# A change to a kernel

A Trainium2 kernel in raw Bass. Each change is traced through the code before it is run; then its result is given, and at the end why.

## The inputs

From the reference program:

~~~python
D_MODEL = 1024
BATCH = 1
SEQ = 1024
DEPTH = 2
DEC_BATCH = 8
DEC_SEQ = 4
PAST_LEN = 8192
PAGE_SIZE = 128
HEAD_DIM = 64
A_HEADS = 8
A_KV_HEADS = 2
CMP_LEN = 32
CMP_STRIDE = 16
CMP_HID = 128
SEL_BLOCK = 64
N_SEL = 16
SWA_WIN = 512
B_HEADS = 4
DILATIONS = ((128, 1), (512, 4), (2048, 16))
C_HEADS = 16
C_KV_HEADS = 4
NUM_BUCKETS = 32
MAX_DISTANCE = 2048
Q_BLOCK = 128
RMS_EPS = 1e-6
NEG = -1e30
TINY = 1e-30
FORCE = 1e9
N_EVEN = (DEPTH + 1) // 2
N_ODD = DEPTH // 2
A_WIDTH = A_HEADS * HEAD_DIM
B_WIDTH = B_HEADS * HEAD_DIM
C_WIDTH = C_HEADS * HEAD_DIM
KV_A = A_KV_HEADS * HEAD_DIM
KV_C = C_KV_HEADS * HEAD_DIM
BIAS_HEADS = A_HEADS + len(DILATIONS) * B_HEADS
EVEN_SIZES = (A_WIDTH, 2 * KV_A, 2 * KV_A, 2 * KV_A, 3 * A_HEADS, A_WIDTH) + (3 * B_WIDTH,) * len(DILATIONS) + (B_WIDTH,)
ODD_SIZES = (C_WIDTH, KV_C, KV_C, C_HEADS, C_WIDTH)
EVEN_IN = sum(EVEN_SIZES)
ODD_IN = sum(ODD_SIZES)
F32 = jnp.float32
kernel_name = 'nsa_dilated_fox_hybrid_step'
def setup_inputs(seed: int = 0) -> dict:
    key = jax.random.key(seed)
    keys = iter(jax.random.split(key, 32))
    n_pages = PAST_LEN // PAGE_SIZE
    n_pool = (5 * DEC_BATCH * n_pages + 3) // 4
    def nrm(shape, scale=1.0):
        return scale * jax.random.normal(next(keys), shape, F32)
    page_table = jax.random.permutation(next(keys), n_pool)[:DEC_BATCH * n_pages].reshape(DEC_BATCH, n_pages).astype(jnp.int32)
    return {
        'x_prompt': nrm((BATCH, SEQ, D_MODEL)),
        'x_sample': nrm((DEC_BATCH, DEC_SEQ, D_MODEL)),
        'cache_nsa': nrm((N_EVEN, n_pool, PAGE_SIZE, 4, A_KV_HEADS, HEAD_DIM)),
        'cache_nsa_win': nrm((N_EVEN, DEC_BATCH, min(SWA_WIN, PAST_LEN), 2, A_KV_HEADS, HEAD_DIM)),
        'cache_dil_w128': nrm((N_EVEN, DEC_BATCH, min(DILATIONS[0][0], PAST_LEN), 2, B_HEADS, HEAD_DIM)),
        'cache_dil_w512': nrm((N_EVEN, DEC_BATCH, min(DILATIONS[1][0], PAST_LEN), 2, B_HEADS, HEAD_DIM)),
        'cache_dil_w2048': nrm((N_EVEN, DEC_BATCH, min(DILATIONS[2][0], PAST_LEN), 2, B_HEADS, HEAD_DIM)),
        'cache_fox': nrm((N_ODD, n_pool, PAGE_SIZE, 2, C_KV_HEADS, HEAD_DIM)),
        'cache_fox_logf': jax.nn.log_sigmoid(2.0 + nrm((N_ODD, n_pool, PAGE_SIZE, C_HEADS))),
        'page_table': page_table,
        'rel_bias': nrm((NUM_BUCKETS, BIAS_HEADS), 0.5),
        'norm_e': 1.0 + nrm((N_EVEN, D_MODEL), 0.05),
        'w_in_e': nrm((N_EVEN, D_MODEL, EVEN_IN), D_MODEL ** -0.5),
        'cmp_pe': nrm((N_EVEN, 2, CMP_LEN, HEAD_DIM), 0.1),
        'cmp_w1': nrm((N_EVEN, 2, CMP_LEN * HEAD_DIM, CMP_HID), (CMP_LEN * HEAD_DIM) ** -0.5),
        'cmp_w2': nrm((N_EVEN, 2, CMP_HID, HEAD_DIM), CMP_HID ** -0.5),
        'w_out_e': nrm((N_EVEN, A_WIDTH + B_WIDTH, D_MODEL), (A_WIDTH + B_WIDTH) ** -0.5),
        'norm_o': 1.0 + nrm((N_ODD, D_MODEL), 0.05),
        'w_in_o': nrm((N_ODD, D_MODEL, ODD_IN), D_MODEL ** -0.5),
        'b_f': 2.0 + nrm((N_ODD, C_HEADS), 0.1),
        'w_out_o': nrm((N_ODD, C_WIDTH, D_MODEL), C_WIDTH ** -0.5),
        'norm_f': 1.0 + nrm((D_MODEL,), 0.05),
    }
def setup_inputs(seed=0):
    import zlib
    import numpy as np
    out = dict(_drawn_inputs(seed))
    spreads = {}
    factors = {'cache_nsa': 3.221, 'cmp_pe': 4.245}
    for name, (base, spread) in spreads.items():
        noise = np.random.default_rng([zlib.crc32(name.encode()), seed]).standard_normal(out[name].shape)
        drawn = base * np.exp(spread * noise) if base else spread * noise
        out[name] = jnp.asarray(drawn.astype(out[name].dtype))
    for name, factor in factors.items():
        out[name] = (out[name] * factor).astype(out[name].dtype)
    return out
~~~

## The kernel

This version passes the check below. Parts that the changes do not touch are left out, as marked.

~~~python
import math
from contextlib import ExitStack, contextmanager
import numpy as np
import concourse.bass as bass
from concourse import mybir
F32 = mybir.dt.float32
ALU = mybir.AluOpType
ACT = mybir.ActivationFunctionType
AX = mybir.AxisListType
ds = bass.ds
D_MODEL = 1024
SEQ = 1024
DEC_BATCH = 8
# ... lines 14 to 21 left out
CMP_LEN, CMP_STRIDE, CMP_HID = 32, 16, 128
# ... lines 23 to 27 left out
N_TOK = DEC_BATCH * DEC_SEQ
N_ALL = SEQ + N_TOK
TILES = SEQ // 128
BIAS_HEADS = A_HEADS + 3 * B_HEADS
N_PAGES = PAST // PAGE
N_POOL = (5 * DEC_BATCH * N_PAGES + 3) // 4
SCALE = HD ** -0.5
QA, KCMP, VCMP, KSEL, VSEL, KWIN, VWIN, GA, ZA, B0 = 0, 512, 640, 768, 896, 1024, 1152, 1280, 1304, 1816
# ... lines 36 to 40 left out
CMP_OUT = [(8 * N_PAGES - 1), (SEQ // CMP_STRIDE - 1)]
# ... lines 42 to 110 left out
    def sem(n):
        held.append(nc.alloc_semaphore(f"{name}_{n}"))
        return held[-1]
# ... lines 114 to 117 left out
    for src, dst in ((E.cache_nsa_win, E.o_win_sample), (E.cache_dil_w128, E.o_dil0_sample), (E.cache_dil_w512, E.o_dil1_sample),
                     (E.cache_dil_w2048, E.o_dil2_sample)):
# ... lines 120 to 122 left out
def project(nc, E, name, sources, gain, weights, out, width, chunks, tail, with_chunk=None):
    KT = D_MODEL // 128
    with ExitStack() as s:
        sb = lambda n, sh: s.enter_context(nc.sbuf_tensor(f"{name}_{n}", sh, F32))
        sem = s.enter_context(signals(nc, name))
        PS = E.PS
        xT = sb("xT", [128, KT, N_ALL])
# ... lines 130 to 136 left out
        x_in, x_free, sumsq, mean, root, normed, turned, xt_done = map(sem, (
            "x_in", "x_free", "sumsq", "mean", "root", "normed", "turned", "xt_done"))
        w_free, prod, evac, g_in, junk = map(sem, ("w_free", "prod", "evac", "g_in", "junk"))
        w_in = [sem("w_in0"), sem("w_in1")]
        stored = [sem(f"stored{t}") for t in range(TILES + 1)]
# ... lines 142 to 149 left out
                def body(i, n):
                    sp.wait_ge(x_free, i + 1)
                    sp.dma_start(x[0:n, :], sources(i, n)).then_inc(x_in, 16)
# ... lines 153 to 155 left out
                def body(i, n):
                    act.wait_ge(x_in, 16 * i + 16)
                    nc.scalar.activation(sq[0:n, :], x[0:n, :], ACT.Square, accum_out=st[0:n, 0:1]).then_inc(sumsq, 1)
                    act.wait_ge(mean, i + 1)
                    nc.scalar.activation(st[0:n, 2:3], st[0:n, 1:2], ACT.Sqrt).then_inc(root, 1)
# ... lines 161 to 179 left out
                def body(i, n):
                    pe.wait_ge(normed, i + 1)
                    pe.sem_inc(junk, 1)
                    for k in range(KT):
                        last = nc.tensor.transpose(PS[:, k * n:(k + 1) * n], xn[0:n, k * 128:(k + 1) * 128], E.ident[0:n, 0:n])
                    last.then_inc(turned, 1)
# ... lines 186 to 199 left out
                def body(c, c2, half, n):
                    sp.wait_ge(w_free, c + 1)
                    sp.dma_start(w[:, half, :, 0:n],
                                 weights[:, ds(c * width, n)].rearrange("(k p) n -> p k n", p=128)).then_inc(w_in[half], 16)
                    if with_chunk and n == width:
                        with_chunk(sp, E, c)
# ... lines 206 to 227 left out
                def body(c, c2, half, n):
                    for t in range(TILES + 1):
                        dve.wait_ge(prod, c * (TILES + 1) + t + 1)
                        dve.sem_inc(junk, 1)
                        dve.wait_ge(stored[t], c * 16 + 16)
                        bank = (half * (TILES + 1) + t) % 6
                        nc.vector.tensor_copy(o[0:size(t), t, 0:n], PS[0:size(t), bank * 512:bank * 512 + n]).then_inc(evac, 1)
# ... lines 235 to 239 left out
                def body(c, c2, half, n):
                    for t in range(TILES + 1):
                        act.wait_ge(evac, c * (TILES + 1) + t + 7)
                        act.dma_start(out[t * 128:t * 128 + size(t), ds(c * width, n)], o[0:size(t), t, 0:n]).then_inc(stored[t], 16)
# ... lines 244 to 246 left out
def make_bias_rows(nc, E):
    kinds = [(0, 0, 8), (1, 0, 8), (2, 8, 4), (3, 12, 4), (4, 16, 4)]
    n = 1152
    with ExitStack() as s:
        sb = lambda nm, sh: s.enter_context(nc.sbuf_tensor(f"rows_{nm}", sh, F32))
# ... lines 252 to 254 left out
        cmp_b = sb("cmp", [128, 8, 120])
        sem = s.enter_context(signals(nc, "rows"))
        loaded, prod, copied, stored = map(sem, ("loaded", "prod", "copied", "stored"))
        cuts = [(0, 512), (512, 1024), (1024, n)]
        with nc.Block() as block:
            @block.sync
            def _(sp):
# ... lines 262 to 264 left out
                at = 0
# ... lines 266 to 292 left out
def prompt_pairs(nc, E, name, pairs):
    NPAIR = len(pairs)
    with ExitStack() as s:
        sb = lambda n, sh: s.enter_context(nc.sbuf_tensor(f"{name}_{n}", sh, F32))
        sem = s.enter_context(signals(nc, name))
        PS = E.PS
# ... lines 299 to 305 left out
        S = sb("S", [128, 4, 2, 1024])
# ... lines 307 to 312 left out
        (score, s_free, limit, prob, turned, value, oT_ok, fin_mm, fin_ok, stored, junk, prep_mm, prep_ok, masked, rd_ok) = map(sem, (
            "score", "s_free", "limit", "prob", "turned", "value", "oT_ok", "fin_mm", "fin_ok", "stored", "junk", "prep_mm", "prep_ok",
            "masked", "rd_ok"))
        copied = [sem("copied0"), sem("copied1")]
# ... lines 317 to 323 left out
        units, unit_at = [], []
# ... lines 325 to 365 left out
        def groups(i):
            per = -(-count[i] // 4)
# ... lines 368 to 370 left out
        def prep_slots(p, n):
# ... lines 372 to 375 left out
            at = 2 * n if n < twice else n + twice
            return [x for x in [at] if x < total_], [at + 1] if n < twice else []
        with nc.Block() as block:
            @block.sync
            def _(sp):
                def load(p):
# ... lines 382 to 452 left out
            def _(pe):
                def hold(signal, value_):
                    if value_ > 0:
                        pe.wait_ge(signal, value_)
                        pe.sem_inc(junk, 1)
# ... lines 458 to 461 left out
                def prepare(p, j):
# ... lines 463 to 477 left out
                    else:
                        h, c, w = x
                        hold(b_in[u], 16 * 2 * (p // 2 + 1))
                        at = c - (1024 - width[p])
# ... lines 482 to 496 left out
                def turn(i):
                    p, n = steps[i]
                    kw = KW[p]
                    at = -1
                    for g, h, j0, nb in groups(i):
                        if h != at:
                            hold(prob, 2 * i + h + 1)
                            at = h
# ... lines 505 to 526 left out
                def finish(p, half):
                    bank6()
                    done["fin"] += 1
                    hold(oT_ok, 2 * p + half + 1)
                    for i in range(4):
                        last = nc.tensor.transpose(PS[:, PREP + 128 * i:PREP + 128 * i + 128], oT[:, half, 128 * i:128 * i + 128], E.ident[:])
                    last.then_inc(fin_mm, 1)
# ... lines 534 to 555 left out
            def _(dve):
                V = nc.vector
                def hold(signal, value_):
                    if value_ > 0:
                        dve.wait_ge(signal, value_)
                        dve.sem_inc(junk, 1)
# ... lines 562 to 607 left out
                def copies(i):
                    p, n = steps[i]
                    for g, h, j0, nb in groups(i):
                        if g % 2:
                            dve.wait_ge(turned, g + 1)
                            V.tensor_copy(pT[0:KW[p], i % 2, h, 128 * j0:128 * (j0 + nb)], t_at(g, KW[p], 0, 128 * nb)).then_inc(copied[1], 1)
                def finish(p, half):
                    u = p % 2
                    x = o[:, u, 4 * half:4 * half + 4]
                    hold(fin_mm, 2 * p + half + 1)
                    V.tensor_scalar(rd[:], x[:, :, :, HD + 1], TINY, None, ALU.max)
                    dve.drain()
                    V.reciprocal(rd[:], rd[:])
                    dve.drain()
                    V.tensor_tensor(x[:, :, :, 0:HD], PS[:, PREP:PREP + 512].rearrange("p (n h d) -> p n h d", n=4, h=2),
                                    rd[:].unsqueeze(3).to_broadcast([128, 4, 2, HD]), ALU.mult).then_inc(fin_ok, 1)
# ... lines 624 to 635 left out
            def _(act):
                def prepare(p, j):
# ... lines 638 to 643 left out
                    if kind == "q":
                        nc.scalar.activation(qT[:, u, 512 * x:512 * x + 512], PS[:, PREP:PREP + 512], ACT.Copy, scale=SCALE).then_inc(prep_ok, 1)
# ... lines 646 to 651 left out
                def probs(i):
                    p, n = steps[i]
                    act.wait_ge(limit, i + 1)
                    for h in range(2):
                        x = S[:, i % 4, h, 0:length[i]]
                        nc.scalar.activation(x, x, ACT.Exp, bias=st[:, i % 4, h:h + 1], accum_out=o[:, p % 2, n, h, HD + 1:HD + 2]).then_inc(prob, 1)
                def copies(i):
                    p, n = steps[i]
                    for g, h, j0, nb in groups(i):
                        if g % 2 == 0:
                            act.wait_ge(turned, g + 1)
                            nc.scalar.activation(pT[0:KW[p], i % 2, h, 128 * j0:128 * (j0 + nb)], t_at(g, KW[p], 0, 128 * nb), ACT.Copy).then_inc(copied[0], 1)
# ... lines 664 to 673 left out
                for i, (p, n) in enumerate(steps):
                    early, late = prep_slots(p + 1, n)
                    copies(i)
# ... lines 677 to 680 left out
                    if n == 4:
                        half_out(p, 0)
                    if p and n == 0:
                        half_out(p - 1, 1)
# ... lines 685 to 861 stand in the diff
    CT = P * C
    W = P * 128
    GT = sum(halves)
    new = new_kv is not None
# ... lines 866 to 868 left out
    with ExitStack() as s:
        sb = lambda n, sh: s.enter_context(nc.sbuf_tensor(f"{name}_{n}", sh, F32))
        sem = s.enter_context(signals(nc, name))
        PS = E.PS
        q_rows = sb("q_rows", [N_TOK, H * HD])
        q_pairs = sb("q_pairs", [N_TOK, P, R, 2 * HD])
        q = sb("q", [128, P, DEC_BATCH, C])
# ... lines 876 to 879 left out
        S = sb("S", [128, NT, CT])
# ... lines 881 to 900 left out
        (q_in, q_paired, q_turned, q_copied, zeroed, oh_in, oh_free, bias_mm, bias_ok, b_in, b_free, new_in, new_free, v_new_in, v_new_free,
         mx_ok, mx_T, diag_ok, m_all, shifted, expd, sums, den, o_ok, oT_ok, oT_in, o_done, stored, step_ok, sel_in, sel_mm, sel_free,
         pn_ok, ranked, sel_out, junk) = map(sem, (
# ... lines 904 to 906 left out
        k_in, k_free, v_in, v_free, k_turned, k_copied, scored, s_free = (
            [sem(f"{n}{j}") for j in range(NH)] for n in
            ("k_in", "k_free", "v_in", "v_free", "k_turned", "k_copied", "scored", "s_free"))
        uses = [NG + (new and j == 0) for j in range(NH)]
        def groups(eng, body, peel=False):
# ... lines 912 to 992 left out
        with nc.Block() as block:
# ... lines 994 to 1006 left out
                    def body(g, last):
                        for j in range(NH):
                            sp.wait_ge(k_free[j], b * NG + g + 1)
                            sp.sem_inc(junk, 1)
                            load_k(sp, b, g, j, kb[j], k_in[j])
# ... lines 1012 to 1019 left out
                    def body(g, last):
                        for j in range(NH):
                            pool.wait_ge(v_free[j], b * NG + g + 1)
                            pool.sem_inc(junk, 1)
                            load_v(pool, b, g, j, vb[j], v_in[j])
                    groups(pool, body)
            @block.tensor
            def _(pe):
                def hold(signal, value):
                    pe.wait_ge(signal, value)
                    pe.sem_inc(junk, 1)
# ... lines 1031 to 1037 left out
                with pe.Fori(0, DEC_BATCH) as b:
                    def turn(j, buf, n):
                        for i in range(n):
                            for p in range(P):
                                last = nc.tensor.transpose(PS[:, kt_bank(j) + (p * n + i) * 128:kt_bank(j) + (p * n + i) * 128 + 128],
                                                           buf[:, i, p * 128:p * 128 + 128], E.ident[:])
                        last.then_inc(k_turned[j], 1)
# ... lines 1045 to 1058 left out
                    def body(g, last):
                        for j in range(NH):
                            hold(k_in[j], 16 * loads[j] * (b * NG + g + 1))
                            turn(j, kb[j], halves[j])
                            pe.drain().then_inc(k_free[j], 1)
                        for j in range(NH):
                            score(j, halves[j], b * uses[j] + (new and j == 0) + g)
# ... lines 1066 to 1101 left out
                    def body(g, last):
                        for j in range(NH):
                            hold(v_in[j], 16 * loads[j] * (b * NG + g + 1))
                            value(vb[j], halves[j], new + g * GT + sum(halves[:j]), not new and j == 0, last and j == NH - 1)
                            pe.drain().then_inc(v_free[j], 1)
# ... lines 1107 to 1112 left out
                def hold(signal, value):
                    dve.wait_ge(signal, value)
                    dve.sem_inc(junk, 1)
# ... lines 1116 to 1138 left out
                    def body(g, last):
                        for j in range(NH):
                            use = b * uses[j] + (new and j == 0) + g
                            tile = g * GT + sum(halves[:j])
                            take_fox(j, halves[j], tile, use) if fox else take(j, halves[j], new + tile, use)
# ... lines 1144 to 1220 left out
                    def body(g, last):
                        for j in range(NH):
                            copy(j, halves[j], b * uses[j] + (new and j == 0) + g)
# ... lines 1224 to 1234 left out
def paged_attention(nc, E, name, src, q0, P, R, new_kv, pool, column, bias, out, select=None):
# ... lines 1236 to 1238 left out
    W = P * 128
    H = 2 * P * R
    UP = 4
    GP = 8
# ... lines 1243 to 1249 left out
    with ExitStack() as s:
        sb = lambda n, sh: s.enter_context(nc.sbuf_tensor(f"{name}_{n}", sh, F32))
        sem = s.enter_context(signals(nc, name))
        PS = E.PS
# ... lines 1254 to 1258 left out
        S = sb("S", [128, NT, CT])
# ... lines 1260 to 1347 left out
        kv = sb("kv", [128, N_PAGES, 2 * W])
        with nc.Block() as block:
            @block.sync
            def _(sp):
                with sp.Fori(0, DEC_BATCH) as b:
# ... lines 1353 to 1362 left out
                    for g in range(GROUPS):
                        sp.wait_ge(kv_free[g], b + 1)
                        sp.sem_inc(junk, 1)
                        _, pages = nc.values_load_multi_w_load_instructions(E.page_table[ds(b, 1), g * GP:(g + 1) * GP], engines=(sp.engine,),
                                                                            min_val=0, max_val=N_POOL - 1)
# ... lines 1368 to 1379 left out
            def _(pe):
                def hold(signal, value):
                    pe.wait_ge(signal, value)
                    pe.sem_inc(junk, 1)
# ... lines 1384 to 1388 left out
                with pe.Fori(0, DEC_BATCH) as b:
                    def turn(u):
                        n = UP if u else 1
                        if u % 2 == 1:
                            hold(kv_in[(u - 1) // 2], 16 * GP * (b + 1))
                        for i in range(n):
                            x = kv[:, (u - 1) * UP + i, :] if u else new[:]
                            for p in range(P):
                                a = (u % 2) * 1024 + (p * n + i) * 128
                                last = nc.tensor.transpose(PS[:, a:a + 128], x[:, p * 128:p * 128 + 128], E.ident[:])
                        last.then_inc(k_turned, 1)
# ... lines 1400 to 1456 left out
            def _(dve):
                V = nc.vector
                def hold(signal, value):
                    dve.wait_ge(signal, value)
                    dve.sem_inc(junk, 1)
# ... lines 1462 to 1465 left out
                with dve.Fori(0, DEC_BATCH) as b:
# ... lines 1467 to 1516 left out
                    V.tensor_scalar(diag[0:CT, :], E.ident[0:CT, 0:CT], m[:, 1:2], None, ALU.mult).then_inc(diag_ok, 1)
# ... lines 1518 to 1550 left out
                    dve.wait_ge(stored, 16 * (b + 1))
                    dve.sem_inc(junk, 1)
            @block.scalar
            def _(act):
                with act.Fori(0, DEC_BATCH) as b:
# ... lines 1556 to 1558 left out
                        nc.scalar.activation(kT[:, u % 2, :, 0:n * 128],
                                             PS[:, (u % 2) * 1024:(u % 2) * 1024 + P * n * 128].rearrange("d (p k) -> d p k", p=P), ACT.Copy).then_inc(k_copied, 1)
                    for g in range(GROUPS + 1):
                        t, n = (1 + (g - 1) * GP, GP) if g else (0, 1)
                        act.wait_ge(shifted, (GROUPS + 1) * b + g + 1)
# ... lines 1564 to 1584 stand in the diff
    sample_attention(nc, E, "s_cmp", E.HE, QA, 1, 4, None, 1, [4],
                     loader(lambda b: E.kc_s[b].rearrange("(i p) w -> p i w", p=128)),
                     loader(lambda b: E.vc_s[b].rearrange("(i p) w -> p i w", p=128)), [1],
                     ("table", E.c_oh_cmp, 0), E.OA[0], rank=True)
    pool = E.cache_nsa[0].rearrange("n p x g d -> n p (x g d)")
    paged_attention(nc, E, "s_sel", E.HE, QA, 1, 4, (KSEL, VSEL), pool, 256, ("table", E.c_oh_sel, 0), E.OA[1], select=E.select)
    cw = E.cache_nsa_win[0].rearrange("b (i p) x g d -> x b p i (g d)", p=128)
    sample_attention(nc, E, "s_win", E.HE, QA, 1, 4, (KWIN, VWIN), 1, [4],
                     loader(lambda b: cw[0][b]), loader(lambda b: cw[1][b]), [1], ("table", E.c_oh_win, 0), E.OA[2])
    for g, (w, dil) in enumerate(DILATIONS):
# ... lines 1595 to 1603 left out
def gates(nc, E):
    HPB = 8
    with ExitStack() as s:
        sb = lambda n, sh, d=F32: s.enter_context(nc.sbuf_tensor(f"gates_{n}", sh, d))
        sem = s.enter_context(signals(nc, "gates"))
        PS = E.PS
# ... lines 1610 to 1612 left out
        upto, after, seq_upto = sb("upto", [128, 128]), sb("after", [128, 128]), sb("seq_upto", [N_TOK, N_TOK])
# ... lines 1614 to 1620 left out
        (cin, zeroed, absd, exp_ok, one_ok, ln_ok, lf_ok, sums, c_ok, turned, neg_ok, out, l_in, l_free, l_turned, lt_ok, summed,
         d_ok, stored, junk, dma_ok, table_in) = map(sem, (
# ... lines 1623 to 1625 left out
        with nc.Block() as block:
            @block.sync
            def _(sp):
                for n in range(TILES):
                    sp.dma_start(f[:, n, :], E.HO[n * 128:n * 128 + 128, FC:ZC]).then_inc(cin, 16)
                sp.wait_ge(zeroed, 1)
# ... lines 1632 to 1643 left out
                for op, os_, c, w, n in rows:
                    sp.dma_start(op.rearrange("a b t x g d -> (a b t) (x g d)"), E.HE[SEQ - n:SEQ, c:c + w]).then_inc(out, 16)
                    v = os_.rearrange("a b t x g d -> (a b) t (x g d)")
                    T = v.shape[1]
                    sp.dma_start(v[:, T - DEC_SEQ:T, :], E.HE[SEQ:N_ALL, c:c + w].rearrange("(b t) w -> b t w", t=DEC_SEQ)).then_inc(out, 16)
# ... lines 1649 to 1741 left out
def mix(nc, E, name, even, weights, x_of, out_of, gain):
    KT = weights.shape[0] // 128
    WZ = KT * 128
    with ExitStack() as s:
        sb = lambda n, sh: s.enter_context(nc.sbuf_tensor(f"{name}_{n}", sh, F32))
        sem = s.enter_context(signals(nc, name))
        PS = E.PS
# ... lines 1749 to 1762 left out
        (w_in, exp_ok, mx_ok, wexp, mixed_ok, turned, mT_ok, prod, y_ok, sumsq, mean, root, stored, junk, ez_free) = map(sem, (
            "w_in", "exp_ok", "mx_ok", "wexp", "mixed_ok", "turned", "mT_ok", "prod", "y_ok", "sumsq", "mean", "root", "stored", "junk", "ez_free"))
# ... lines 1765 to 1771 left out
        with nc.Block() as block:
# ... lines 1773 to 1822 left out
            def _(dve):
# ... lines 1824 to 1828 left out
                def silu(n, h):
# ... lines 1830 to 1896 left out
            def _(pe):
# ... lines 1898 to 1910 left out
                pe.wait_ge(w_in, 16 if even else 32)
                tiles(pe, body)
def load_constants(nc, E, s):
    sb = lambda n, sh: s.enter_context(nc.sbuf_tensor(n, sh, F32))
    E.PS = s.enter_context(nc.psum_tensor("PS", [128, 4096], F32))
    E.ident, E.flip, E.causal, E.same_half = (sb(n, [128, 128]) for n in ("ident", "flip", "causal", "same_half"))
    E.tabx = sb("tabx", [33, BIAS_HEADS])
    E.ones = sb("ones", [128, 128])
    E.halves = sb("halves", [2, 128])
    E.spread = sb("spread", [8, 128])
    E.group_of = sb("group_of", [64, 4])
    E.half_of = sb("half_of", [64, 4])
    E.c_all = sb("c_all", [128, TILES, C_HEADS])
    cin, table = s.enter_context(nc.semaphore("constants_in")), s.enter_context(nc.semaphore("table_in"))
    E.states = s.enter_context(nc.semaphore("states"))
# ... lines 1926 to 1941 left out
    E.HE, E.HO = dram("HE", (N_ALL, EVEN_IN)), dram("HO", (N_ALL, ODD_IN))
    E.rows = dram("bias_rows", (29, 1152))
    E.cmp_rows = dram("cmp_rows", (8, 128, 120))
    E.kc_p, E.vc_p = dram("kc_p", (CMP_OUT[1] + 1, 128)), dram("vc_p", (CMP_OUT[1] + 1, 128))
    E.kc_s, E.vc_s = dram("kc_s", (DEC_BATCH, CMP_OUT[0] + 1, 128)), dram("vc_s", (DEC_BATCH, CMP_OUT[0] + 1, 128))
    E.decay = dram("decay", (DEC_BATCH, 128, C_HEADS * N_PAGES))
    E.new_bias = dram("new_bias", (N_TOK, C_HEADS * 4))
    E.neg_c = dram("neg_c", (C_HEADS, SEQ))
    E.OA = [dram(f"OA{i}", (N_ALL, A_HEADS * OW)) for i in range(3)]
    E.OB = [dram(f"OB{i}", (N_ALL, B_HEADS * OW)) for i in range(3)]
    E.OC = dram("OC", (N_ALL, C_HEADS * OW))
    E.select = dram("select", (DEC_BATCH, 8, 2 * N_PAGES))
    E.H1 = dram("H1", (N_ALL, D_MODEL))
def pair(kind, src, q, k, v, out, o, bias, first, kv, shared, order=1):
    return dict(kind=kind, src=src, q=q, k=k, v=v, out=out, o=o, bias=bias, first=first, kv=kv, shared=shared, order=order)
def even_pairs(E):
    pairs = []
    for name, kind, k0, v0, out, bias, first in (("cmp", "cmp", 0, 0, E.OA[0], 0, lambda n: n),
                                                 ("win", "rows", KWIN, VWIN, E.OA[2], 0, lambda n: max(0, n - 4)),
                                                 ("sel", "rows", KSEL, VSEL, E.OA[1], 8, lambda n: 0)):
# ... lines 1962 to 1964 left out
    for g, (kind, first, order) in enumerate((("rows", lambda n: max(0, n - 1), 1), ("rows", lambda n: n - n % 2, 4), ("halves", lambda n: n, 16))):
        at = B0 + 768 * g
        for x in range(B_HEADS // 2):
            c = at + 128 * x
            pairs.append(pair(kind, E.HE, c, c + 256, c + 512, E.OB[g], 2 * x * OW, 16 + 4 * g + 2 * x, first, (g, x), False, order))
    return pairs
# ... lines 1971 to 1973 left out
def program(nc, E):
    with ExitStack() as s:
        scratch(nc, E)
        load_constants(nc, E, s)
        make_bias_rows(nc, E)
        rows = lambda ap: ap.rearrange("a t d -> (a t) d")
        either = lambda p, q: lambda i, n: rows(p)[ds(i * 128, n), :] if n == 128 else rows(q)
# ... lines 1981 to 1987 stand in the diff
        project(nc, E, "odd", h1, E.norm_o, E.w_in_o[0], E.HO, 368, 7, 0)
        gates(nc, E)
        prompt_pairs(nc, E, "fox", odd_pairs(E))
        pool = E.cache_fox[0].rearrange("n p x g d -> n p (x g d)")
        paged_attention(nc, E, "s_fox", E.HO, QC, 2, 4, (KC, VC), pool, 0, ("fox",), E.OC)
        mix(nc, E, "out_o", False, E.w_out_o[0], h1, either(E.o_y_prompt, E.o_y_sample), E.norm_f.unsqueeze(0))
        with nc.Block() as block:
            @block.sync
            def _(sp):
                sp.wait_ge(E.states, 16 * 4 * DEC_BATCH)
_INS = ["x_prompt", "x_sample", "cache_nsa", "cache_nsa_win", "cache_dil_w128", "cache_dil_w512", "cache_dil_w2048",
        "cache_fox", "cache_fox_logf", "page_table", "rel_bias", "norm_e", "w_in_e", "cmp_pe", "cmp_w1", "cmp_w2",
        "w_out_e", "norm_o", "w_in_o", "b_f", "w_out_o", "norm_f"]
_OUTS = [
    ("y_prompt", (1, SEQ, D_MODEL)), ("y_sample", (DEC_BATCH, DEC_SEQ, D_MODEL)),
# ... lines 2003 to 2014 left out
    E, arrays = Env(), {}
# ... lines 2016 to 2018 left out
        E.__dict__[name] = nc.dram_tensor(f"in_{name}", a.shape, mybir.dt.from_np(a.dtype), kind="ExternalInput").ap()
# ... lines 2020 to 2028 left out
~~~

## The check

Each version is built for the chip and then run in the instruction-level simulator with its race detector on. The run must end, and the outputs must be finite and agree with the reference within bounds. A version can fail by a data race, a semaphore race, a deadlock, NaN or inf, wrong values, a read of memory that it has not written, or a refusal by the build. The simulator fills memory that was never written with NaN and refuses most reads of bytes that still belong to an earlier tile.

## Change 1, to the kernel above

~~~diff
--- before.py
+++ after.py
@@ -685,177 +685,243 @@
                     for j in late:
                         prepare(p + 1, j)
                 half_out(NPAIR - 1, 1)
-def compress(nc, E, name, NB, pair_tiles, load, loads, out_k, out_v):
-    per = min(8, pair_tiles)
-    GR = pair_tiles // per
-    NCH = pair_tiles * 16
-    NK = NCH - 1
-    VT = -(-NCH // 128)
-    KR = min(128, NCH)
-    EV = 2 * GR
-    w = per * 128
+def compress(nc, E, name):
+    SLOTS = 5
+    units = [(None, 0, 1, CMP_OUT[1])] + [(b, h, 4, 255 + h) for b in range(DEC_BATCH) for h in range(2)]
+    NU = len(units)
+    first_group = [sum(x[2] for x in units[:u]) for u in range(NU + 1)]
+    source = [(u, q) for u in range(NU) for q in range(units[u][2])]
+    n_dma = [4 if units[u][0] is None else 8 for u, q in source]
+    landed = lambda n: 16 * sum(n_dma[x] for x in range(n + 1) if x % SLOTS == n % SLOTS)
+    chunks = lambda u: 64 * units[u][2]
+    start = lambda u: 0 if units[u][1] else 1
+    pages_of = E.cache_nsa[0].rearrange("n p x g d -> n p (x g d)")
     with ExitStack() as s:
         sb = lambda n, sh: s.enter_context(nc.sbuf_tensor(f"{name}_{n}", sh, F32))
         sem = s.enter_context(signals(nc, name))
         PS = E.PS
-        pairs = sb("pairs", [128, GR, per, 2, 256])
-        xT = sb("xT", [128, 2, 2, 8, NCH])
+        pairs = sb("pairs", [128, SLOTS, 4, 2, 256])
+        xT = sb("xT", [128, 2, 2, 2, 8, 257])
         w1 = sb("w1", [128, 2, 16, CMP_HID])
         w2 = sb("w2", [CMP_HID, 2, HD])
         pe_rows, pe_T = sb("pe_rows", [32, 128]), sb("pe_T", [128, 32])
-        pb, npb = sb("pb", [128, 2]), sb("npb", [128, 2])
-        ex, xb = sb("ex", [128, NCH]), sb("xb", [128, NCH])
-        hid = sb("hid", [128, 2, 2, NCH])
-        res = sb("res", [128, 2, VT, 128])
-        (w_in, ready, out_ok, hidden, expd, h_free, silu, made, res_free, stored, junk, setup) = map(sem, (
-            "w_in", "ready", "out_ok", "hidden", "expd", "h_free", "silu", "made", "res_free", "stored", "junk", "setup"))
-        turned, copied = ([sem(f"{n}{l}") for l in range(2)] for n in ("turned", "copied"))
-        p_in = [sem(f"p_in{g}") for g in range(GR)]
-        p_free = [sem(f"p_free{g}") for g in range(GR)]
-        def loop(eng, body):
-            if NB == 1:
-                body(0)
-            else:
-                with eng.Fori(0, NB) as b:
-                    body(b)
-        def copy_turned(eng, b, e, l):
-            kv, gr = e // GR, e % GR
-            eng.wait_ge(turned[l], EV * b + e + 1)
+        pb, hb = sb("pb", [128, 2]), sb("hb", [128, 2])
+        th, xb = sb("th", [128, 2, 2, 256]), sb("xb", [128, 2, 2, 256])
+        hid = sb("hid", [128, 2, 2, 256])
+        res = sb("res", [128, 2, 2, 2, 128])
+        zero = sb("zero", [DEC_BATCH, 128])
+        (w_in, ready, setup, turned, hidden, tanh_ok, x_ok, silu, out_mm, made, junk, zeroed) = map(sem, (
+            "w_in", "ready", "setup", "turned", "hidden", "tanh_ok", "x_ok", "silu", "out_mm", "made", "junk", "zeroed"))
+        copied = [sem(f"copied{l}") for l in range(2)]
+        p_in = [sem(f"p_in{x}") for x in range(SLOTS)]
+        stored = [sem(f"stored{x}") for x in range(2)]
+        zero_out = sem("zero_out")
+        def t_bank(k, l):
+            return 1024 * (k % 2) + 512 * l
+        def copy_turned(eng, u, q, kv, l):
+            k = 2 * (first_group[u] + q) + kv
+            eng.wait_ge(turned, k + 1)
             for g in range(2):
-                dst = xT[64 * l:64 * l + 64, kv, g, :, gr * per * 16:(gr + 1) * per * 16]
-                x = PS[64 * g:64 * g + 64, l * 1024:l * 1024 + w].rearrange("p (n l) -> p l n", l=8)
+                dst = xT[64 * l:64 * l + 64, u % 2, kv, g, :, 1 + 64 * q:65 + 64 * q]
+                x = PS[64 * g:64 * g + 64, t_bank(k, l):t_bank(k, l) + 512].rearrange("p (n l) -> p l n", l=8)
                 last = nc.vector.tensor_copy(dst, x) if l else nc.scalar.activation(dst, x, ACT.Copy)
             last.then_inc(copied[l], 1)
+        def hidden_ps(x, w):
+            v = PS[:, 2048 + 512 * (x % 2):2560 + 512 * (x % 2)].rearrange("p (g n) -> p g n", g=2)
+            return v[:, :, 0:w]
         with nc.Block() as block:
             @block.sync
             def _(sp):
                 sp.dma_start(w1[:], E.cmp_w1[0].rearrange("k (c p) h -> p k c h", p=128)).then_inc(w_in, 16)
                 sp.dma_start(w2[:], E.cmp_w2[0].rearrange("k h d -> h k d")).then_inc(w_in, 16)
                 sp.dma_start(pe_rows[:], E.cmp_pe[0].rearrange("k (c l) d -> (k c) (l d)", l=2)).then_inc(w_in, 16)
-                def body(b):
-                    for g in range(GR):
-                        sp.wait_ge(p_free[g], b + 1)
-                        sp.sem_inc(junk, 1)
-                        load(sp, b, g, pairs[:, g], p_in[g])
-                loop(sp, body)
+                for n, (u, q) in enumerate(source):
+                    b, h = units[u][0], units[u][1]
+                    x = n % SLOTS
+                    if n >= SLOTS:
+                        sp.wait_ge(turned, 2 * (n - SLOTS) + 2)
+                    if b is None:
+                        for i in range(4):
+                            sp.dma_start(pairs[:, x, i], E.HE[256 * i:256 * i + 256, KCMP:KCMP + 256].rearrange("(p l) w -> p l w", l=2)).then_inc(p_in[x], 16)
+                    else:
+                        at = 32 * h + 8 * q
+                        _, pages = nc.values_load_multi_w_load_instructions(E.page_table[b:b + 1, at:at + 8], engines=(sp.engine,),
+                                                                            min_val=0, max_val=N_POOL - 1)
+                        for i in range(8):
+                            sp.dma_start(pairs[64 * (i % 2):64 * (i % 2) + 64, x, i // 2],
+                                         pages_of[ds(pages[i], 1), :, 0:256].rearrange("x (p l) w -> (x p) l w", l=2)).then_inc(p_in[x], 16)
             @block.gpsimd
             def _(pool):
-                def body(b):
-                    pool.wait_ge(made, 2 * (b + 1))
-                    pool.sem_inc(junk, 1)
-                    for kv, out in enumerate((out_k, out_v)):
-                        o = out(b).rearrange("(i p) w -> p i w", p=KR)
-                        pool.dma_start(o, res[0:KR, kv]).then_inc(stored, 16)
-                    pool.wait_ge(stored, 32 * (b + 1))
-                    pool.sem_inc(res_free, 1)
-                loop(pool, body)
+                nc.gpsimd.memset(zero[:], 0.0).then_inc(zeroed, 1)
+                pool.wait_ge(zeroed, 1)
+                for o in (E.kc_s, E.vc_s):
+                    pool.dma_start(o[:, CMP_OUT[0]], zero[:]).then_inc(zero_out, 16)
+                for u, (b, h, _, NK) in enumerate(units):
+                    for kv in range(2):
+                        pool.wait_ge(made, 2 * u + kv + 1)
+                        dst = (E.kc_p, E.vc_p)[kv] if b is None else (E.kc_s, E.vc_s)[kv][b]
+                        at = 255 * h
+                        for i in range(2):
+                            n = min(128, NK - 128 * i)
+                            if n > 0:
+                                pool.dma_start(dst[at + 128 * i:at + 128 * i + n], res[0:n, u % 2, kv, i]).then_inc(stored[u % 2], 16)
+                pool.wait_ge(zero_out, 32)
+                for x in range(2):
+                    pool.wait_ge(stored[x], sum(32 if units[u][0] is None else 64 for u in range(NU) if u % 2 == x))
             @block.tensor
             def _(pe):
+                def hold(signal, value_):
+                    if value_ > 0:
+                        pe.wait_ge(signal, value_)
+                        pe.sem_inc(junk, 1)
+                def turn(u, j):
+                    q, kv = j // 2, j % 2
+                    n = first_group[u] + q
+                    k = 2 * n + kv
+                    if kv == 0:
+                        hold(p_in[n % SLOTS], landed(n))
+                    for l in range(2):
+                        hold(copied[l], k - 1)
+                    for l in range(2):
+                        for i in range(4):
+                            at = t_bank(k, l) + 128 * i
+                            last = nc.tensor.transpose(PS[:, at:at + 128], pairs[:, n % SLOTS, i, l, kv * 128:kv * 128 + 128], E.ident[:])
+                    last.then_inc(turned, 1)
+                def out_layer(u, kv):
+                    x = 2 * u + kv
+                    NK = units[u][3]
+                    hold(silu, x + 1)
+                    hold(made, x - 1)
+                    for i in range(2):
+                        n = min(128, NK - 128 * i)
+                        for g in range(2):
+                            if n > 0:
+                                at = 3072 + 512 * kv + 128 * i + 64 * g
+                                last = nc.tensor.matmul(PS[0:n, at:at + 64], hid[:, kv, g, 128 * i:128 * i + n], w2[:, kv, :], start=True, stop=True)
+                    last.then_inc(out_mm, 1)
+                def hidden_layers(u):
+                    NK = units[u][3]
+                    a = start(u)
+                    after = {8 * j + 1: j for j in range(2 * units[u + 1][2])} if u + 1 < NU else {}
+                    for kv in range(2):
+                        x = 2 * u + kv
+                        for l in range(2):
+                            hold(copied[l], 2 * first_group[u + 1] - 1 + kv)
+                        hold(tanh_ok, x - 1)
+                        hold(x_ok, x - 1)
+                        for g in range(2):
+                            for c in range(16):
+                                at = a + c // 8
+                                last = nc.tensor.matmul(hidden_ps(x, NK)[:, g], w1[:, kv, c, :], xT[:, u % 2, kv, g, c % 8, at:at + NK],
+                                                        start=(c == 0), stop=(c == 15))
+                                if g == 1 and c == 15:
+                                    last.then_inc(hidden, 1)
+                                j = after.get(32 * kv + 16 * g + c)
+                                if j is not None:
+                                    turn(u + 1, j)
+                            if g == 0 and x:
+                                out_layer((x - 1) // 2, (x - 1) % 2)
                 pe.wait_ge(w_in, 48)
-                nc.tensor.transpose(PS[:, 0:32], pe_rows[:], E.ident[0:32, 0:32]).then_inc(setup, 1)
-                pe.wait_ge(ready, 1)
+                nc.tensor.transpose(PS[:, 2048:2080], pe_rows[:], E.ident[0:32, 0:32]).then_inc(setup, 1)
+                turn(0, 0)
+                turn(0, 1)
+                hold(ready, 1)
                 for kv in range(2):
                     for c in range(16):
-                        last = nc.tensor.matmul(PS[:, 512 * (kv + 1):512 * (kv + 1) + 1], w1[:, kv, c, :],
+                        last = nc.tensor.matmul(PS[:, 3072 + 512 * kv:3073 + 512 * kv], w1[:, kv, c, :],
                                                 pe_T[:, kv * 16 + c:kv * 16 + c + 1], start=(c == 0), stop=(c == 15))
                 last.then_inc(setup, 1)
-                pe.wait_ge(ready, 2)
-                def body(b):
-                    for kv in range(2):
-                        for gr in range(GR):
-                            if kv == 0:
-                                pe.wait_ge(p_in[gr], 16 * loads * (b + 1))
-                                pe.sem_inc(junk, 1)
-                            for l in range(2):
-                                pe.wait_ge(copied[l], EV * b + kv * GR + gr + 1)
-                                pe.sem_inc(junk, 1)
-                                for i in range(per):
-                                    last = nc.tensor.transpose(PS[:, l * 1024 + i * 128:l * 1024 + i * 128 + 128],
-                                                               pairs[:, gr, i, l, kv * 128:kv * 128 + 128], E.ident[:])
-                                last.then_inc(turned[l], 1)
-                            if kv:
-                                pe.drain().then_inc(p_free[gr], 1)
-                    def hidden_layer(kv, g):
-                        for l in range(2):
-                            pe.wait_ge(copied[l], EV * b + (kv + 1) * GR + 1)
-                            pe.sem_inc(junk, 1)
-                        pe.wait_ge(h_free, 4 * b + 2 * kv + g + 1)
-                        pe.sem_inc(junk, 1)
-                        for c in range(16):
-                            last = nc.tensor.matmul(PS[:, 2048 + 512 * g:2048 + 512 * g + NK], w1[:, kv, c, :],
-                                                    xT[:, kv, g, c % 8, c // 8:c // 8 + NK], start=(c == 0), stop=(c == 15))
-                        last.then_inc(hidden, 1)
-                    def out_layer(kv):
-                        pe.wait_ge(silu, 4 * b + 2 * kv + 3)
-                        pe.sem_inc(junk, 1)
-                        for i in range(VT):
-                            for g in range(2):
-                                o = 3072 + 512 * kv + i * 128 + g * 64
-                                last = nc.tensor.matmul(PS[0:KR, o:o + 64], hid[:, kv, g, i * 128:i * 128 + KR], w2[:, kv, :], start=True, stop=True)
-                        last.then_inc(out_ok, 1)
-                    hidden_layer(0, 0)
-                    hidden_layer(0, 1)
-                    hidden_layer(1, 0)
-                    out_layer(0)
-                    hidden_layer(1, 1)
-                    out_layer(1)
-                loop(pe, body)
+                hold(ready, 2)
+                for u in range(NU):
+                    hidden_layers(u)
+                out_layer(NU - 1, 1)
             @block.vector
             def _(dve):
-                dve.sem_inc(h_free, 2)
-                dve.sem_inc(silu, 1)
-                dve.sem_inc(copied[1], 1)
-                nc.vector.memset(hid[:], 0.0)
-                dve.wait_ge(setup, 1)
-                nc.vector.tensor_copy(pe_T[:], PS[:, 0:32]).then_inc(ready, 1)
-                dve.wait_ge(setup, 2)
+                V = nc.vector
+                def hold(signal, value_):
+                    if value_ > 0:
+                        dve.wait_ge(signal, value_)
+                        dve.sem_inc(junk, 1)
+                def finish(x):
+                    u, kv = x // 2, x % 2
+                    NK = units[u][3]
+                    if x >= 0:
+                        hold(tanh_ok, x + 1)
+                        V.tensor_scalar(xb[:, kv, :, 0:NK], hidden_ps(x, NK), pb[:, kv:kv + 1], None, ALU.add).then_inc(x_ok, 1)
+                        hold(out_mm, x - 1)
+                        dve.drain()
+                        V.scalar_tensor_tensor(hid[:, kv, :, 0:NK], th[:, kv, :, 0:NK], 1.0, xb[:, kv, :, 0:NK], ALU.add, ALU.mult).then_inc(silu, 1)
+                def leave(x):
+                    u, kv = x // 2, x % 2
+                    NK = units[u][3]
+                    if u >= 2 and kv == 0:
+                        hold(stored[u % 2], 16 * sum(2 if units[y][0] is None else 4 for y in range(u) if y % 2 == u % 2))
+                    hold(out_mm, x + 1)
+                    n = min(128, NK)
+                    m = NK - 128
+                    at = 3072 + 512 * kv
+                    last = V.tensor_copy(res[0:n, u % 2, kv, 0], PS[0:n, at:at + 128])
+                    if m > 0:
+                        last = V.tensor_copy(res[0:m, u % 2, kv, 1], PS[0:m, at + 128:at + 256])
+                    last.then_inc(made, 1)
+                def copies(u, j):
+                    if j == 0 and units[u][1]:
+                        hold(copied[0], 2 * first_group[u])
+                        hold(turned, 2 * first_group[u] + 1)
+                        dve.drain()
+                        V.tensor_copy(xT[:, u % 2, :, :, :, 0:1], xT[:, 1 - u % 2, :, :, :, 256:257])
+                    copy_turned(dve, u, j // 2, j % 2, 1)
+                hold(w_in, 48)
+                hold(setup, 1)
+                V.tensor_copy(pe_T[:], PS[:, 2048:2080])
+                V.tensor_scalar(w2[:], w2[:], 0.5, None, ALU.mult)
+                dve.drain().then_inc(ready, 1)
+                copies(0, 0)
+                copies(0, 1)
+                hold(setup, 2)
                 for kv in range(2):
-                    nc.vector.tensor_copy(pb[:, kv:kv + 1], PS[:, 512 * (kv + 1):512 * (kv + 1) + 1])
+                    V.tensor_copy(pb[:, kv:kv + 1], PS[:, 3072 + 512 * kv:3073 + 512 * kv])
                 dve.drain()
-                nc.vector.tensor_scalar(npb[:], pb[:], -1.0, None, ALU.mult).then_inc(ready, 1)
-                def body(b):
-                    for e in range(EV):
-                        copy_turned(dve, b, e, 1)
-                    for k in range(4):
-                        kv, g = k // 2, k % 2
-                        dve.wait_ge(expd, 4 * b + k + 1)
-                        nc.vector.tensor_scalar(xb[:, 0:NK], PS[:, 2048 + 512 * g:2048 + 512 * g + NK], pb[:, kv:kv + 1], None, ALU.add)
-                        dve.drain().then_inc(h_free, 1)
-                        nc.vector.tensor_scalar(ex[:, 0:NK], ex[:, 0:NK], 1.0, None, ALU.add)
-                        dve.drain()
-                        nc.vector.reciprocal(ex[:, 0:NK], ex[:, 0:NK])
-                        dve.drain()
-                        nc.vector.tensor_tensor(hid[:, kv, g, 0:NK], xb[:, 0:NK], ex[:, 0:NK], ALU.mult).then_inc(silu, 1)
-                        if k == 2:
-                            out_copy(b, 0)
-                    out_copy(b, 1)
-                def out_copy(b, kv):
-                    if kv == 0:
-                        dve.wait_ge(res_free, b + 1)
-                        dve.sem_inc(junk, 1)
-                    dve.wait_ge(out_ok, 2 * b + kv + 1)
-                    dve.sem_inc(junk, 1)
-                    nc.vector.tensor_copy(res[0:KR, kv].rearrange("p i w -> p (i w)"), PS[0:KR, 3072 + 512 * kv:3072 + 512 * kv + VT * 128]).then_inc(made, 1)
-                dve.sem_inc(res_free, 1)
-                loop(dve, body)
+                V.tensor_scalar(hb[:], pb[:], 0.5, None, ALU.mult)
+                dve.drain().then_inc(ready, 1)
+                for u in range(NU):
+                    last = u + 1 == NU
+                    J = 0 if last else 2 * units[u + 1][2]
+                    for kv in range(2):
+                        x = 2 * u + kv
+                        for j in range(4 * kv, 4 * kv + 4):
+                            if j < J:
+                                copies(u + 1, j)
+                            if j % 4 == 0 and x:
+                                finish(x - 1)
+                            if j % 4 == 2 and x:
+                                leave(x - 1)
+                finish(2 * NU - 1)
+                leave(2 * NU - 1)
             @block.scalar
             def _(act):
-                act.sem_inc(copied[0], 1)
-                for g in range(GR):
-                    act.sem_inc(p_free[g], 1)
+                def curve(x):
+                    u, kv = x // 2, x % 2
+                    NK = units[u][3]
+                    if x >= 2:
+                        act.wait_ge(silu, x - 1)
+                        act.sem_inc(junk, 1)
+                    act.wait_ge(hidden, x + 1)
+                    nc.scalar.activation(th[:, kv, :, 0:NK], hidden_ps(x, NK), ACT.Tanh, bias=hb[:, kv:kv + 1], scale=0.5).then_inc(tanh_ok, 1)
+                copy_turned(act, 0, 0, 0, 0)
+                copy_turned(act, 0, 0, 1, 0)
                 act.wait_ge(ready, 2)
-                def body(b):
-                    for e in range(EV):
-                        copy_turned(act, b, e, 0)
-                    for k in range(4):
-                        kv, g = k // 2, k % 2
-                        act.wait_ge(hidden, 4 * b + k + 1)
-                        act.sem_inc(junk, 1)
-                        act.wait_ge(silu, 4 * b + k + 1)
-                        act.sem_inc(junk, 1)
-                        nc.scalar.activation(ex[:, 0:NK], PS[:, 2048 + 512 * g:2048 + 512 * g + NK], ACT.Exp,
-                                             bias=npb[:, kv:kv + 1], scale=-1.0).then_inc(expd, 1)
-                loop(act, body)
+                act.sem_inc(junk, 1)
+                for u in range(NU):
+                    J = 0 if u + 1 == NU else 2 * units[u + 1][2]
+                    for kv in range(2):
+                        x = 2 * u + kv
+                        for j in range(4 * kv, 4 * kv + 4):
+                            if j < J:
+                                copy_turned(act, u + 1, j // 2, j % 2, 0)
+                            if j % 4 == 0 and x:
+                                curve(x - 1)
+                curve(2 * NU - 1)
 def sample_attention(nc, E, name, src, q0, P, R, new_kv, NG, halves, load_k, load_v, loads, bias, out, select=None, rank=False):
     fox = bias[0] == "fox"
     C = 8 * R
@@ -1564,21 +1630,6 @@
                         nc.scalar.activation(S[:, t:t + n, :], S[:, t:t + n, :], ACT.Exp).then_inc(expd, 1)
                     act.wait_ge(step_ok, b + 1)
                     act.dma_start(out[ds(SEQ + b * 4, 4), :].rearrange("t (h w) -> h t w", w=OW), o[:]).then_inc(stored, 16)
-def run_compress(nc, E):
-    pool = E.cache_nsa[0].rearrange("n p x g d -> n p (x g d)")
-    def load_pages(eng, b, g, tile, signal):
-        for i in range(16):
-            if i % 8 == 0:
-                _, pages = nc.values_load_multi_w_load_instructions(E.page_table[ds(b, 1), 16 * g + i:16 * g + i + 8], engines=(eng.engine,),
-                                                                    min_val=0, max_val=N_POOL - 1)
-            page = pages[i % 8]
-            eng.dma_start(tile[64 * (i % 2):64 * (i % 2) + 64, i // 2],
-                          pool[ds(page, 1), :, 0:256].rearrange("x (p l) w -> (x p) l w", l=2)).then_inc(signal, 16)
-    def load_prompt(eng, b, g, tile, signal):
-        for i in range(4):
-            eng.dma_start(tile[:, i], E.HE[256 * i:256 * i + 256, KCMP:KCMP + 256].rearrange("(p l) w -> p l w", l=2)).then_inc(signal, 16)
-    compress(nc, E, "cmp_p", 1, 4, load_prompt, 4, lambda b: E.kc_p, lambda b: E.vc_p)
-    compress(nc, E, "cmp_s", DEC_BATCH, 32, load_pages, 16, lambda b: E.kc_s[b], lambda b: E.vc_s[b])
 def run_sample_even(nc, E):
     def loader(x):
         return lambda eng, b, g, half, tile, signal: eng.dma_start(tile[:], x(b)).then_inc(signal, 16)
@@ -1981,7 +2032,7 @@
         h1 = lambda i, n: E.H1[ds(i * 128, n), :]
         x_in = either(E.x_prompt, E.x_sample)
         project(nc, E, "even", x_in, E.norm_e, E.w_in_e[0], E.HE, 512, 8, 280, shift_states)
-        run_compress(nc, E)
+        compress(nc, E, "cmp")
         prompt_pairs(nc, E, "pa", even_pairs(E))
         run_sample_even(nc, E)
         mix(nc, E, "out_e", True, E.w_out_e[0], x_in, h1, None)
~~~

### Trace

1. Hunks in order.
   - Hunk 1 rewrites `compress`. There is one call, with 17 units: prompt (NK 63), then 8 batches × halves (NK 255, 256). Buffers are `pairs` (5 slots), `xT` [.., 257], `th`, `xb`, `hid`, `res`, `zero`. PSUM: turns in banks 0-3, hidden in 4-5, output in 6-7. Semaphores are `turned`, `copied[l]`, `p_in[x]`, `hidden`, `tanh_ok`, `x_ok`, `silu`, `out_mm`, `made`, `stored[x]`, `zeroed`, `zero_out`. Silu moves from Exp to Tanh.
   - Hunk 2 removes `run_compress`.
   - Hunk 3 calls `compress(nc, E, "cmp")`.

2. Space and names. Bytes per partition: `pairs` 40960, `xT` 65792, `w1` 16384, `w2` 512, `pe_rows`/`pe_T` 640, `th`+`xb`+`hid`+`res` 16384, `zero` 512, about 141 KB. The old sample call had 65536 for `pairs` and 65536 for `xT` alone. Semaphores: 12+2+5+2+1 = 22, against 24 before, and 12 names meet 12 targets. Both shrink.

3. Index map. `first_group` = 0,1,5,9,...,65. Pages `at = 32*h + 8*q` run 0..31 for h=0 and 32..63 for h=1. Eight pages fill four 128-pair tiles, giving 512 PSUM columns = 64 chunks × 8. These go to columns `1 + 64 * q:65 + 64 * q`, ending at 257 for q=3. Hidden reads `at:at+NK` with at = a, a+1. Prompt: 1..63 and 2..64. h=0: 1..255 and 2..256. h=1: 0..255 and 1..256. All lie in written columns if column 0 is carried. Output rows 255*h give 0..254 and 255..510, disjoint. These agree with 511 results.

4. Is column 0 carried safely? For u=2, `copies(2, 0)` holds `copied[0]` >= 10 (scalar has copied k=0..9) and `turned` >= 11, then drains before reading `xT[1]` column 256. The turned value comes from `turn(2,0)`, issued in `hidden_layers(1)` after all matmuls of unit 0, the last readers of `xT[0]`; matmuls complete in program order, by the Trainium skill's TensorE page. The consumer waits `copied[1]` >= 2*first_group[3]-1, which follows the carry on the vector queue. The operand is [128,2,2,8,1] with nested strides 4112, 2056, 257: 32 steps of 257 when merged, four free dimensions if not. Nothing printed shows how the builder merges them.

5. May a later unit overwrite column 256 before that carry reads it? Unit 3's scalar copy needs its turn, which needs `copied[1]` counts that the vector engine adds only after the carry. Ordered.

6. Turn banks. `t_bank(k, l)` uses banks 0,1 for even k and 2,3 for odd k. `hold(copied[l], k - 1)` means copy k-2 is done. k=2 waits 1; k=129 waits 128. Each bank has a single reader: scalar for l=0, vector for l=1. No collision.

7. Hidden banks 4+x%2. Unit x waits `tanh_ok` and `x_ok` >= x-1, so x-2's two readers are finished. Vector reads bank x only after `hold(tanh_ok, x + 1)`, so scalar and vector never share it. Group g=1's start clears bits in the bank holding group 0, but group 0 has finished its 16 matmuls and clearing leaves data alone. Turns interleaved at position 8j+1 write other banks. The sums survive.

8. Output banks. `out_layer(x)` waits `silu` >= x+1 and `made` >= x-1, so `leave(x-2)` has read the bank. For setup, column 3072 is read into `pb` before any `silu`, and 2048..2079 is read before `ready` reaches 2.

9. SBUF reuse. `th[kv]`: `curve(x)` waits `silu` >= x-1, and finish(x-2) has read it. `hid[kv]`: `hold(out_mm, x - 1)`. `xb` to `hid` has `dve.drain()`. `res`: before u=2 the wait is `stored[0]` >= 32 (two prompt DMAs); before u=3, `stored[1]` >= 64; before u=4, 32+64 = 96. The pool's final totals are 544 and 512, from one DMA per kv for NK=63 and two otherwise. Matching.

10. Can DMA counts be met by mixed increments? Slot 0: n=0 gives 64, n=5 waits 192. Load n+5 follows `turned` 2n+2, hence after load n was fully landed and both kv turns ended. `stored[x]` gets new increments only after `made`, itself after the full wait. Every wait is for the full total in flight. `junk` has many writers and no waiter.

11. Deadlock walk, start. PE: setup 1, turns k=0,1 (no copy waits), `ready` 1, then `setup` 2, `ready` 2. Vector: `ready` 1, two copies, `setup` 2, `ready` 2. Scalar copies both before waiting on `ready`. Advances.

12. Walk u=0. Turns at positions 1,9,17,25 fall in kv=0. At 33, j=4; scalar copies it then runs `curve(0)`, needing `hidden` 1, already issued. Vector runs `finish(0)`, giving `silu` 1. At 41, k=7 needs `copied` 6 (j=3). After 47, `out_layer(0)` takes `silu` 1. At 49, k=8 needs `copied` 7 (j=4), and vector copies j=6 before `leave(0)`, whose `out_mm` 1 was issued at 47. At 57, k=9 needs 8 (j=5). No cycle.

13. Middle trip, x=2. `copied` >= 9 is j=6, copied before `leave(0)`. Turn at 9 (k=11) needs `copied` 10; `out_layer(1)` after 15 needs `silu` 2 from `finish(1)`, which comes right after `copies(2,0)`. Last unit: J=0 but the j loops still call `curve`, `finish` and `leave`; the tails deal with x=33 and `out_layer(16, 1)` precedes the last `leave`. Counts reach 34.

14. Arithmetic. `th` = tanh(0.5·ps + 0.5·pb), `hid` = (th+1)(ps+pb), and `w2` halved: exactly x·sigmoid(x). `w2` is halved after `w_in` 48 and PE first uses it after `silu`. `hb` reads `pb` across a drain. The two-input vector op starts both inputs at partition 0; its reads of PSUM take one input.

15. Unwritten reads? `hid` loses its memset, but `out_layer` reads only n rows up to NK, and `leave` reads only rows n and m. `kc_s` row 511 is now zeroed from `zero`, gated by `zeroed` and `zero_out` 32. `kc_p` has 64 rows; the old code stored 64 (KR), the new one stores 63. Row 63 is therefore never written. Whether `prompt_pairs` reads it depends on `KW[p]` and the load, which are left out. `CMP_OUT[1]` = 63 is the valid count, so nothing printed shows that read.

16. Static SP code makes 64 page loads of 8 values instead of a loop. Paged attention already holds 64 values in a body; how registers are recycled is not printed.

17. Weighing. No printed line gives a race, cycle or wrong count. The riskiest new access is the column-0 carry, closed by `hold(copied[0], 2 * first_group[u])`, the `turned` hold and the drain. The open risk is row 63 of `kc_p` / `vc_p`, which would appear as a read of unwritten memory or NaN. The forecast is a pass.

Verdict before the run: it passes the check (chance of passing: 77 in 100).

### Result

The version passed the check. It also gave the right result on a Trainium2 chip.

## Why change 1 passed

A near version failed with a data race:

~~~text
PsumBankConflict: PSUM bank conflict (core 0): DVE READ(PS) and the earlier Activation READ(PS) both use PSUM bank 4, partitions 0-31, and nothing orders them: the earlier instruction is Activation instruction #114 and engine DVE is only synchronized with Activation instructions through #109.
Prior Instruction I-13210 : ACT Activation wait:S[cmp_hidden]>=1 out=[dt.float32@cmp_th_set:[[1024, 128], [256, 2], [1, 63]]] in=[dt.float32@PS_set+2048:[[4096, 128], [256, 2], [1, 63]], dt.float32@cmp_hb_set:[[2, 128], [1, 1]], 0.5, 0] func=ActivationFunctionType.Tanh  update:S[cmp_tanh_ok]++1
[cut]
~~~

From that version to this one:

~~~diff
--- before.py
+++ after.py
@@ -847,7 +847,6 @@
                     NK = units[u][3]
                     if x >= 0:
-                        hold(hidden, x + 1)
+                        hold(tanh_ok, x + 1)
                         V.tensor_scalar(xb[:, kv, :, 0:NK], hidden_ps(x, NK), pb[:, kv:kv + 1], None, ALU.add).then_inc(x_ok, 1)
-                        hold(tanh_ok, x + 1)
                         hold(out_mm, x - 1)
                         dve.drain()
~~~

The place where the near version broke is the hidden-layer PSUM bank, which two engines read, as in the old code, where Vector waited on `expd` first. `curve` (Scalar, `ACT.Tanh`) and `finish` (Vector, the `ALU.add` into `xb`) both take `hidden_ps(x, NK)`, in bank 4 or 5.

`hold(tanh_ok, x + 1)` stands before the Vector read. `tanh_ok` is incremented by the Tanh itself on completion, so Vector starts only when Scalar has left the bank. On the other side, PE refills a bank only after `hold(tanh_ok, x - 1)` and `hold(x_ok, x - 1)`.

The near version waited `hold(hidden, x + 1)` before the Vector read and took `tanh_ok` only after it. Both readers were then released by the same `hidden` count. The message names this pair: DVE READ and Activation READ, bank 4, with the prior instruction a Tanh waiting `S[cmp_hidden]>=1` over 63 columns, which is x = 0.

The deciding rule comes from the message and from the Trainium skill's PSUM page: two engines on one bank and quadrant at once collide, read against read included. On a chip the near version risks PSUM_COLLISION and wrong data (not run). The passing version gave the right result there.

The trace in hindsight. Step 7 decided it: it names `hold(tanh_ok, x + 1)` as what keeps Scalar and Vector off one bank. Step 17 ranked the column-0 carry as riskiest instead, although the near version broke at the step 7 line.

The recounts agree: 141184 bytes for the buffers that step 2 lists (`pb` and `hb` add 16), 22 semaphores, `stored` totals 544 and 512, and 34 as the last count.

Step 4 left open how the builder merges the strides 4112, 2056 and 257, and step 16 how registers are recycled over 64 page loads; the build and run settle that both are accepted. Step 15 rested on left-out lines for row 63 of `kc_p`; the simulator pass shows no harmful read of it there.

To carry over. When a change lets Scalar and Vector both read one bank and quadrant of a matmul result in PSUM, check that the second reader waits on the first reader's completion, not just on the matmul's, and that the refill is ordered after both.
